# Full-length input buffer in the norm phase, and a new stage order in the output phase's software pipeline

A Trainium2 kernel in raw Bass, reviewed for correctness before it was run.

## The reference

~~~python
import jax, jax.numpy as jnp
from jax import lax
import numpy as np
D_MODEL = 1024
BATCH = 1
SEQ = 512
DEPTH = 2
DEC_BATCH = 1
DEC_SEQ = 1024
PAST_LEN = 128
HEAD_DIM = 64
GRID_W = 64
Q_BLOCK = 128
ROT_DIM = HEAD_DIM // 4
ROPE_THETA = 500000.0
AXIAL_THETA = 10000.0
A_PATTERNS = ((128, 1), (512, 4), (2048, 16))
A_HEADS_PER_GROUP = 4
A_GROUPS = len(A_PATTERNS)
A_WIDTH = A_GROUPS * A_HEADS_PER_GROUP * HEAD_DIM
A_OUT = A_HEADS_PER_GROUP * HEAD_DIM
B_Q_HEADS = 12
B_KV_HEADS = 4
B_Q_WIDTH = B_Q_HEADS * HEAD_DIM
B_KV_WIDTH = B_KV_HEADS * HEAD_DIM
AB_IN = 3 * A_WIDTH + B_Q_WIDTH + 2 * B_KV_WIDTH
AB_OUT = A_OUT + B_Q_WIDTH
C_Q_HEADS = 16
C_KV_HEADS = 4
C_RADIUS = 128
C_Q_WIDTH = C_Q_HEADS * HEAD_DIM
C_KV_WIDTH = C_KV_HEADS * HEAD_DIM
C_IN = C_Q_WIDTH + 2 * C_KV_WIDTH
N_EXPERTS = 16
EXPERT_FF = 1024
CAPACITY_FACTOR = 2
N_EVEN = (DEPTH + 1) // 2
N_ODD = DEPTH // 2
NEG_INF = -1e30
EPS = 1e-6
kernel_name = "hybrid_dilated_axial_sink_ec_encoder"
def rms_norm(x, g):
    xf = x.astype(jnp.float32)
    y = xf * lax.rsqrt(jnp.mean(xf * xf, axis=-1, keepdims=True) + EPS)
    return (y * g.astype(jnp.float32)).astype(x.dtype)
def rope_angles(pos, dim, theta):
    exps = jnp.arange(0, dim, 2, dtype=jnp.float32) / dim
    inv = jnp.power(jnp.float32(theta), -exps)
    ang = pos.astype(jnp.float32)[:, None] * inv[None, :]
    return jnp.cos(ang), jnp.sin(ang)
def apply_rope(x, cos, sin):
    shape = (cos.shape[0],) + (1,) * (x.ndim - 3) + (cos.shape[-1],)
    c = cos.reshape(shape).astype(x.dtype)
    s = sin.reshape(shape).astype(x.dtype)
    half = x.shape[-1] // 2
    x1, x2 = x[..., :half], x[..., half:]
    return jnp.concatenate([x1 * c - x2 * s, x2 * c + x1 * s], axis=-1)
def partial_rope(x, cos, sin):
    return jnp.concatenate([apply_rope(x[..., :ROT_DIM], cos, sin), x[..., ROT_DIM:]], axis=-1)
def banded_attention(q, k, v, radius, sink=None):
    b, n, hkv, g, dh = q.shape
    r = radius
    nb = -(-n // r)
    npad = nb * r
    qp = jnp.pad(q, ((0, 0), (0, npad - n), (0, 0), (0, 0), (0, 0))).reshape(b, nb, r, hkv, g, dh)
    pad_kv = ((0, 0), (r, npad - n + r), (0, 0), (0, 0))
    kp = jnp.pad(k, pad_kv).reshape(b, nb + 2, r, hkv, dh)
    vp = jnp.pad(v, pad_kv).reshape(b, nb + 2, r, hkv, dh)
    kw = jnp.concatenate([kp[:, :-2], kp[:, 1:-1], kp[:, 2:]], axis=2)
    vw = jnp.concatenate([vp[:, :-2], vp[:, 1:-1], vp[:, 2:]], axis=2)
    s = jnp.einsum('bnqhgd,bnkhd->bnhgqk', qp, kw,
                   preferred_element_type=jnp.float32) * (dh ** -0.5)
    blk = jnp.arange(nb)[:, None]
    qpos = blk * r + jnp.arange(r)[None, :]
    kpos = (blk - 1) * r + jnp.arange(3 * r)[None, :]
    kq = kpos[:, None, :]
    valid = (jnp.abs(kq - qpos[:, :, None]) <= r) & (kq >= 0) & (kq < n)
    s = jnp.where(valid[None, :, None, None], s, NEG_INF)
    m = jnp.max(s, axis=-1, keepdims=True)
    if sink is not None:
        sk = sink.astype(jnp.float32)[None, None, :, :, None, None]
        m = jnp.maximum(m, sk)
    e = jnp.exp(s - m)
    den = jnp.sum(e, axis=-1, keepdims=True)
    if sink is not None:
        den = den + jnp.exp(sk - m)
    o = jnp.einsum('bnhgqk,bnkhd->bnqhgd', (e / den).astype(v.dtype), vw)
    lse = (m + jnp.log(den))[..., 0]
    o = o.reshape(b, npad, hkv, g, dh)[:, :n]
    lse = lse.transpose(0, 1, 4, 2, 3).reshape(b, npad, hkv, g)[:, :n]
    return o, lse
def dilated_window_attn(q, k, v, window, dilation):
    b, l, h, dh = q.shape
    n = l // dilation
    def to_sub(t):
        return t.reshape(b, n, dilation, h, dh).transpose(0, 2, 1, 3, 4).reshape(b * dilation, n, h, dh)
    radius = window // (2 * dilation)
    o, lse = banded_attention(to_sub(q)[:, :, :, None, :], to_sub(k), to_sub(v), radius)
    o = o[:, :, :, 0].reshape(b, dilation, n, h, dh).transpose(0, 2, 1, 3, 4).reshape(b, l, h, dh)
    lse = lse[..., 0].reshape(b, dilation, n, h).transpose(0, 2, 1, 3).reshape(b, l, h)
    return o, lse
def dense_block_attention(q, k, v):
    b, l, hkv, g, dh = q.shape
    qb = q.reshape(b, l // Q_BLOCK, Q_BLOCK, hkv, g, dh).transpose(1, 0, 2, 3, 4, 5)
    scale = dh ** -0.5
    def one_block(qi):
        s = jnp.einsum('bqhgd,bkhd->bhgqk', qi, k, preferred_element_type=jnp.float32) * scale
        p = jax.nn.softmax(s, axis=-1)
        return jnp.einsum('bhgqk,bkhd->bqhgd', p.astype(v.dtype), v)
    o = lax.map(one_block, qb)
    return o.transpose(1, 0, 2, 3, 4, 5).reshape(b, l, hkv * g * dh)
def mixer_ab(h, w_in, qn_a, kn_a, qn_b, kn_b, w_out):
    b, l, _ = h.shape
    proj = h @ w_in
    splits = [A_WIDTH, 2 * A_WIDTH, 3 * A_WIDTH, 3 * A_WIDTH + B_Q_WIDTH,
              3 * A_WIDTH + B_Q_WIDTH + B_KV_WIDTH]
    qa, ka, va, qb, kb, vb = jnp.split(proj, splits, axis=-1)
    a_shape = (b, l, A_GROUPS, A_HEADS_PER_GROUP, HEAD_DIM)
    qa = rms_norm(qa.reshape(a_shape), qn_a[:, None, :])
    ka = rms_norm(ka.reshape(a_shape), kn_a[:, None, :])
    va = va.reshape(a_shape)
    cos, sin = rope_angles(jnp.arange(l), ROT_DIM, ROPE_THETA)
    qa = partial_rope(qa, cos, sin)
    ka = partial_rope(ka, cos, sin)
    outs, lses = [], []
    for gi, (window, dil) in enumerate(A_PATTERNS):
        o, lse = dilated_window_attn(qa[:, :, gi], ka[:, :, gi], va[:, :, gi], window, dil)
        outs.append(o)
        lses.append(lse)
    wgt = jax.nn.softmax(jnp.stack(lses, axis=0), axis=0)
    oa = jnp.einsum('gblh,gblhd->blhd', wgt.astype(h.dtype), jnp.stack(outs, axis=0)).reshape(b, l, A_OUT)
    g_b = B_Q_HEADS // B_KV_HEADS
    qb = rms_norm(qb.reshape(b, l, B_KV_HEADS, g_b, HEAD_DIM), qn_b)
    kb = rms_norm(kb.reshape(b, l, B_KV_HEADS, HEAD_DIM), kn_b)
    vb = vb.reshape(b, l, B_KV_HEADS, HEAD_DIM)
    rows = l // GRID_W
    t = jnp.arange(rows * GRID_W)
    half = HEAD_DIM // 2
    cr, sr = rope_angles(t // GRID_W, half, AXIAL_THETA)
    cc, sc = rope_angles(t % GRID_W, half, AXIAL_THETA)
    def axial(x):
        return jnp.concatenate([apply_rope(x[..., :half], cr, sr),
                                apply_rope(x[..., half:], cc, sc)], axis=-1)
    ob = dense_block_attention(axial(qb), axial(kb), vb)
    return jnp.concatenate([oa, ob], axis=-1) @ w_out
def mixer_c(h, w_in, qn, kn, sink, w_out):
    b, l, _ = h.shape
    proj = h @ w_in
    q, k, v = jnp.split(proj, [C_Q_WIDTH, C_Q_WIDTH + C_KV_WIDTH], axis=-1)
    g_c = C_Q_HEADS // C_KV_HEADS
    q = rms_norm(q.reshape(b, l, C_KV_HEADS, g_c, HEAD_DIM), qn)
    k = rms_norm(k.reshape(b, l, C_KV_HEADS, HEAD_DIM), kn)
    v = v.reshape(b, l, C_KV_HEADS, HEAD_DIM)
    cos, sin = rope_angles(jnp.arange(l), ROT_DIM, ROPE_THETA)
    q = partial_rope(q, cos, sin)
    k = partial_rope(k, cos, sin)
    o, _ = banded_attention(q, k, v, C_RADIUS, sink.reshape(C_KV_HEADS, g_c))
    return o.reshape(b, l, C_Q_WIDTH) @ w_out
def expert_choice_moe(h, w_router, w_gate, w_up, w_down):
    b, l, d = h.shape
    t = b * l
    xt = h.reshape(t, d)
    aff = jax.nn.softmax(jnp.matmul(xt, w_router, preferred_element_type=jnp.float32), axis=-1)
    cap = CAPACITY_FACTOR * t // N_EXPERTS
    gates, idx = lax.top_k(aff.T, cap)
    xe = xt[idx]
    hid = jax.nn.silu(jnp.einsum('ecd,edf->ecf', xe, w_gate)) * jnp.einsum('ecd,edf->ecf', xe, w_up)
    ye = jnp.einsum('ecf,efd->ecd', hid, w_down)
    contrib = (gates[..., None] * ye.astype(jnp.float32)).astype(h.dtype).reshape(-1, d)
    y = jnp.zeros_like(xt).at[idx.reshape(-1)].add(contrib)
    return y.reshape(b, l, d)
def encode(x, norm_mix, norm_ffn, w_in_ab, qn_a, kn_a, qn_b, kn_b, w_out_ab,
           w_in_c, qn_c, kn_c, sink_c, w_out_c, w_router, w_gate, w_up, w_down):
    for layer in range(DEPTH):
        h = rms_norm(x, norm_mix[layer])
        j = layer // 2
        if layer % 2 == 0:
            x = x + mixer_ab(h, w_in_ab[j], qn_a[j], kn_a[j], qn_b[j], kn_b[j], w_out_ab[j])
        else:
            x = x + mixer_c(h, w_in_c[j], qn_c[j], kn_c[j], sink_c[j], w_out_c[j])
        h = rms_norm(x, norm_ffn[layer])
        x = x + expert_choice_moe(h, w_router[layer], w_gate[layer], w_up[layer], w_down[layer])
    return x
def setup_inputs(seed: int = 0) -> dict:
    key = jax.random.key(seed)
    ks = jax.random.split(key, 20)
    f32 = jnp.float32
    def nrm(k, shape, scale):
        return jax.random.normal(k, shape, f32) * scale
    def gain(k, shape):
        return 1.0 + 0.05 * jax.random.normal(k, shape, f32)
    return {
        "x_prompt": nrm(ks[0], (BATCH, SEQ, D_MODEL), 1.0),
        "x_sample": nrm(ks[1], (DEC_BATCH, DEC_SEQ, D_MODEL), 1.0),
        "norm_mix": gain(ks[2], (DEPTH, D_MODEL)),
        "norm_ffn": gain(ks[3], (DEPTH, D_MODEL)),
        "w_in_ab": nrm(ks[4], (N_EVEN, D_MODEL, AB_IN), D_MODEL ** -0.5),
        "qn_a": gain(ks[5], (N_EVEN, A_GROUPS, HEAD_DIM)),
        "kn_a": gain(ks[6], (N_EVEN, A_GROUPS, HEAD_DIM)),
        "qn_b": gain(ks[7], (N_EVEN, HEAD_DIM)),
        "kn_b": gain(ks[8], (N_EVEN, HEAD_DIM)),
        "w_out_ab": nrm(ks[9], (N_EVEN, AB_OUT, D_MODEL), AB_OUT ** -0.5),
        "w_in_c": nrm(ks[10], (N_ODD, D_MODEL, C_IN), D_MODEL ** -0.5),
        "qn_c": gain(ks[11], (N_ODD, HEAD_DIM)),
        "kn_c": gain(ks[12], (N_ODD, HEAD_DIM)),
        "sink_c": nrm(ks[13], (N_ODD, C_Q_HEADS), 0.5),
        "w_out_c": nrm(ks[14], (N_ODD, C_Q_WIDTH, D_MODEL), C_Q_WIDTH ** -0.5),
        "w_router": nrm(ks[15], (DEPTH, D_MODEL, N_EXPERTS), D_MODEL ** -0.5),
        "w_gate": nrm(ks[16], (DEPTH, N_EXPERTS, D_MODEL, EXPERT_FF), D_MODEL ** -0.5),
        "w_up": nrm(ks[17], (DEPTH, N_EXPERTS, D_MODEL, EXPERT_FF), D_MODEL ** -0.5),
        "w_down": nrm(ks[18], (DEPTH, N_EXPERTS, EXPERT_FF, D_MODEL), EXPERT_FF ** -0.5),
    }
def reference(x_prompt, x_sample, norm_mix, norm_ffn, w_in_ab, qn_a, kn_a, qn_b, kn_b, w_out_ab,
              w_in_c, qn_c, kn_c, sink_c, w_out_c, w_router, w_gate, w_up, w_down):
    y_prompt = encode(x_prompt, norm_mix, norm_ffn, w_in_ab, qn_a, kn_a, qn_b, kn_b, w_out_ab,
                      w_in_c, qn_c, kn_c, sink_c, w_out_c, w_router, w_gate, w_up, w_down)
    y_sample = encode(x_sample, norm_mix, norm_ffn, w_in_ab, qn_a, kn_a, qn_b, kn_b, w_out_ab,
                      w_in_c, qn_c, kn_c, sink_c, w_out_c, w_router, w_gate, w_up, w_down)
    return (y_prompt, y_sample)
_drawn_inputs = setup_inputs
def setup_inputs(seed=0):
    import zlib
    import numpy as np
    out = dict(_drawn_inputs(seed))
    spreads = {}
    factors = {'norm_mix': 2.91,
     'qn_a': 5.127,
     'kn_a': 5.827,
     'qn_b': 5.88,
     'kn_b': 5.768,
     'qn_c': 5.93,
     'kn_c': 6.644,
     'sink_c': 8.0}
    for name, (base, spread) in spreads.items():
        noise = np.random.default_rng([zlib.crc32(name.encode()), seed]).standard_normal(out[name].shape)
        drawn = base * np.exp(spread * noise) if base else spread * noise
        out[name] = __import__('jax').numpy.asarray(drawn.astype(out[name].dtype))
    for name, factor in factors.items():
        out[name] = (out[name] * factor).astype(out[name].dtype)
    return out
~~~

## The kernel before

This version passed the check below.

Parts that the change does not touch are left out, as marked.

~~~python
from contextlib import ExitStack
import numpy as np
import concourse.bass as bass
from concourse import mybir
F32 = mybir.dt.float32
F32R = mybir.dt.float32r
U32 = mybir.dt.uint32
ALU = mybir.AluOpType
ACT = mybir.ActivationFunctionType
AX = mybir.AxisListType
P = 128
SEQ, DEC_SEQ = 512, 1024
TOK = SEQ + DEC_SEQ
NT = TOK // P
PT = SEQ // P
D = 1024
KD = D // P
HD = 64
GROUPS = 4
B_NQ, C_NQ = 3, 4
A_OUT = 4 * HD
NE, FF = 16, 1024
CAP_P, CAP_S = 2 * SEQ // NE, 2 * DEC_SEQ // NE
CAP = CAP_P + CAP_S
EPS = 1e-6
SCALE = HD ** -0.5
REC = HD + 2
BLK = 4
WQ = 4
STRIDES = {"b": (1, 1), "c": (1, 1), "a1": (1, 1), "a4": (4, 4), "a16": (4, 8)}
def positions(kind):
    tiles = []
    for n, stride in zip((SEQ, DEC_SEQ), STRIDES[kind]):
        tiles.append(np.arange(n).reshape(n // stride, stride).T.reshape(-1, P))
    return np.concatenate(tiles)
def angles(pos, dim, theta):
    exps = np.arange(0, dim, 2, dtype=np.float32) / np.float32(dim)
    inv = np.power(np.float32(theta), -exps).astype(np.float32)
    ang = pos.astype(np.float32)[..., None] * inv
    return np.cos(ang).astype(np.float32), np.sin(ang).astype(np.float32)
def rope_tables():
    part = []
# ... lines 43 to 49 left out
    axial = np.stack([np.concatenate([cr, cr, cc, cc], -1), np.concatenate([-sr, sr, -sc, sc], -1)], 2)
    return np.ascontiguousarray(part), np.ascontiguousarray(axial.transpose(1, 0, 2, 3))
MASKS = {"c": (0, 384), "a": (384, 384), "mod4": (768, 128), "mod2": (896, 128)}
def mask_table():
# ... lines 54 to 56 left out
    parts = [np.where(abs(k - q) <= 128, 0, neg), np.where(abs(k - q) <= 64, 0, neg),
             np.where(q % 4 == own % 4, 0, neg), np.where(q % 2 == own % 2, 0, neg)]
    return np.concatenate(parts, 1).astype(np.float32)
class Phase:
    def __init__(self, nc, state):
# ... lines 62 to 64 left out
    def sb(self, name, shape, dt=F32):
        return self.mem.enter_context(self.nc.sbuf_tensor(f"{name}_{self.state['n']}", shape, dt))
    def psum(self, name, shape):
        return self.mem.enter_context(self.nc.psum_tensor(f"{name}_{self.state['n']}", shape, F32))
    def sem(self, name):
        s = self.sems.enter_context(self.nc.semaphore(f"{name}_{self.state['n']}"))
        self.names.append(s)
        return s
    def pool_dma_sem(self, name):
        return self.state["kept"].enter_context(self.nc.semaphore(f"{name}_{self.state['n']}"))
    def clear_previous(self, eng):
        for s in self.state["old"]:
            eng.sem_clear(s)
# ... lines 78 to 92 left out
def spread(ap, axis, n):
    ap = ap.unsqueeze(axis)
    shape = list(ap.shape)
    shape[axis] = n
    return ap.broadcast_to(shape)
def exact3(eng, out, a, b, start, stop):
    (ah, al), (bh, bl) = a, b
    eng.matmul(out, ah, bh, start=start, stop=False)
    eng.matmul(out, ah, bl, start=False, stop=False)
    return eng.matmul(out, al, bh, start=False, stop=stop)
def pipeline(eng, stages, peel=0):
    deepest = max(lag for _, lag in stages)
    first = min(NT, (max(deepest + 2, peel) + 1) // 2 * 2)
    def step(s, par):
        for stage, lag in stages:
            if not isinstance(s, int) or 0 <= s - lag < NT:
                stage(s - lag, (par - lag) % 2)
    for s in range(first):
        step(s, s % 2)
    if first < NT:
        with eng.Fori(first // 2, NT // 2) as i:
            for b in range(2):
                step(2 * i + b, b)
    for s in range(NT, NT + deepest):
        step(s, s % 2)
def after(eng, sem, n):
    if not isinstance(n, int) or n > 0:
        eng.wait_ge(sem, n)
def dma_turn(n, b):
    return (n // 2 + 1) * 16 if isinstance(n, int) else 8 * (n - b) + 16
def norm_phase(nc, state, x_rows, gain, identity, hT):
    ph = Phase(nc, state)
    hTh, hTl = hT
    xb = ph.sb("xb", [P, 2, D])
    sq = ph.sb("sq", [P, D])
    hb = ph.sb("hb", [P, 2, D])
    gb = ph.sb("gb", [P, D])
    ident = ph.sb("ident", [P, P])
    ss = ph.sb("ss", [P, 2])
    ms = ph.sb("ms", [P, 2])
    rstd = ph.sb("rstd", [P, 2])
    half = ph.sb("half", [P, 1])
    pst = ph.psum("pst", [P, 2, KD, P])
    const_in = ph.sem("const_in")
    x_in = [ph.sem("x_in0"), ph.sem("x_in1")]
    squared, rstd_ready, h_ready = ph.sem("squared"), ph.sem("rstd_ready"), ph.sem("h_ready")
    turned, high_out, low_out = ph.sem("turned"), ph.sem("high_out"), ph.sem("low_out")
    order, tally = ph.sem("pool_order"), ph.sem("tally")
    x_t = x_rows.rearrange("(t p) d -> t p d", p=P)
    def cols(n):
        return slice(n * P, (n + 1) * P) if isinstance(n, int) else bass.ds(n * P, P)
    with nc.Block() as block:
        @block.sync
        def _(sp):
            ph.clear_previous(sp)
            def load(n, b):
                after(sp, h_ready, n - 1)
                sp.dma_start(xb[:, b, :], x_t[n]).then_inc(x_in[b], 16)
                if isinstance(n, int) and n == 0:
                    sp.dma_start(gb[:, :], gain).then_inc(const_in, 16)
                    sp.dma_start(ident[:, :], identity).then_inc(const_in, 16)
            pipeline(sp, [(load, 0)])
        @block.scalar
        def _(act):
            def square(n, b):
                act.wait_ge(x_in[b], dma_turn(n, b))
                after(act, rstd_ready, n - 1)
                after(act, squared, n)
                act.activation(sq[:, :], xb[:, b, :], ACT.Square, accum_out=ss[:, b:b + 1]).then_inc(squared, 1)
            def high(n, b):
                act.wait_ge(turned, n + 1)
                act.copy(hTh[:, :, cols(n)], pst[:, b]).then_inc(high_out, 1)
            pipeline(act, [(square, 0), (high, 1)])
        @block.gpsimd
        def _(pool):
            pool.memset(half[:, :], -0.5).then_inc(order, 1)
            pool.wait_ge(order, 1)
            def root(n, b):
                wait_alone(pool, squared, n + 1, tally)
                pool.tensor_scalar(ms[:, b:b + 1], ss[:, b:b + 1], 1.0 / D, EPS, ALU.mult, ALU.add).then_inc(order, 1)
                pool.wait_ge(order, n + 2)
                after(pool, h_ready, n - 1)
                pool.tensor_tensor(rstd[:, b:b + 1], ms[:, b:b + 1], half[:, :], ALU.pow).then_inc(rstd_ready, 1)
            pipeline(pool, [(root, 0)])
        @block.vector
        def _(dve):
            dve.wait_ge(const_in, 32)
            def scale(n, b):
                dve.wait_ge(rstd_ready, n + 1)
                after(dve, turned, n - 1)
                dve.scalar_tensor_tensor(hb[:, b, :], xb[:, b, :], rstd[:, b:b + 1], gb[:, :],
                                         ALU.mult, ALU.mult).then_inc(h_ready, 1)
            def low(n, b):
                dve.wait_ge(high_out, n + 1)
                dve.tensor_tensor(hTl[:, :, cols(n)], pst[:, b], hTh[:, :, cols(n)].bitcast(F32),
                                  ALU.subtract).then_inc(low_out, 1)
            pipeline(dve, [(scale, 0), (low, 1)])
        @block.tensor
        def _(pe):
            pe.wait_ge(const_in, 32)
            def turn(n, b):
                pe.wait_ge(h_ready, n + 1)
                after(pe, low_out, n - 1)
                for k in range(KD):
                    ins = pe.transpose(pst[:, b, k, :], hb[:, b, k * P:(k + 1) * P], ident[:, :])
                ins.then_inc(turned, 1)
            pipeline(pe, [(turn, 0)])
    ph.close()
def token_tile(row, t, kind):
    g = t >= PT
    stride, first, n, u = STRIDES[kind][g], SEQ * g, (SEQ, DEC_SEQ)[g], t - PT * g
    r, part = divmod(u, n // stride // P)
    by = row[:, first:first + n].rearrange("p (i r) -> p r i", r=stride)
    return by[:, r, part * P:(part + 1) * P]
def segments(kind, nq):
    out = []
    for lo, hi, h in [(0, PT, h) for h in range(nq)] + [(PT, NT, h) for h in range(nq)]:
        for t in range(lo, hi):
            if kind == "b":
                out.append((h, t, lo, hi - lo, None))
                continue
            if kind == "a16":
                out.append((h, t, t, 1, MASKS["mod4" if t < PT else "mod2"][0]))
                continue
            start, end = lo, hi
            if kind == "a4":
                start, end = (t, t + 1) if t < PT else (t - (t - PT) % 2, t - (t - PT) % 2 + 2)
            first, last = max(start, t - 1), min(end, t + 2)
            base = MASKS["c" if kind == "c" else "a"][0]
            out.append((h, t, first, last - first, base + (first - t + 1) * P))
    return out
def plan(kind, nq):
    units, segs = [], segments(kind, nq)
    while segs:
# ... lines 227 to 229 left out
        units.append((take, [blocks[k:k + BLK] for k in range(0, len(blocks), BLK)]))
    return units
def attention_phase(nc, state, name, steps, hT, identity, masks, table, sink=None):
    ph = Phase(nc, state)
    hTh, hTl = hT
    NS = len(steps)
# ... lines 236 to 239 left out
    NC = (nq + 2 * nkv) * HD
    KC = 512 if name == "b" else 3 * P
    W = 64 if name == "b" else 16
    S1, R1 = (2, 16) if name == "b" else (1, 8)
    raw_out = name == "a"
    OC = REC if raw_out else HD
    TC = (nq + 2 * nkv) * P
    plans = [plan(s["kind"], nq) for s in steps]
    AB = 1 if name == "b" else 0
# ... lines 249 to 255 left out
    EARLY = [NT - 2, NT]
    UT, BT, DT, AT, TT = unit0[-1], batch0[-1], dv0[-1], ac0[-1], NT * NS
# ... lines 258 to 264 left out
    half = ph.sb("half", [P, nh])
    sq = ph.sb("sq", [P, 2, nh * HD])
    ss = ph.sb("ss", [P, 2, nh])
    ms = ph.sb("ms", [P, 2, nh])
    rstd = ph.sb("rstd", [P, 2, nh])
    qn = ph.sb("qn", [P, 2, nh * HD])
    qx = ph.sb("qx", [P, 2, nh, W])
    qc = ph.sb("qc", [P, nh, W])
    QS = ph.sb("QS", [P, 2, nq, 2, HD], F32R)
    KS = ph.sb("KS", [P, 2, nkv, 2, 2, HD], F32R)
    qT = ph.sb("qT", [P, nq, TOK], F32R)
    kT = ph.sb("kT", [P, nkv, 2, TOK], F32R)
    V = ph.sb("V", [P, NT, nkv * HD])
# ... lines 278 to 284 left out
    if masks is not None:
        MW = masks.shape[1]
# ... lines 287 to 298 left out
    QC = KD // WQ * NC
# ... lines 300 to 315 left out
    ST = store0[NS]
    NCONST = 2 + NS + (masks is not None) + (sink is not None)
    with nc.Block() as block:
# ... lines 319 to 341 left out
        def _(pool):
            chain = Chain(pool, pool_order)
            PER = (NT * 2 + WQ) * NS
            pool.memset(half[:, :], -0.5).then_inc(half_ready, 1)
            pool.wait_ge(half_ready, 1)
            with pool.Fori(0, turns) as g:
                chain.base, chain.n = g * PER, 0
                for s, st in enumerate(steps):
                    if s == 0:
                        pool.wait_ge(const_in, 16 * NCONST)
                    for t in range(NT):
                        b, n = t % 2, g * TT + s * NT + t
                        wait_alone(pool, summed, n + 1, tally)
                        chain.link(pool.tensor_scalar(ms[:, b, :], ss[:, b, :], 1.0 / HD, EPS, ALU.mult, ALU.add))
                        pool.tensor_tensor(rstd[:, b, :], ms[:, b, :], half[:, :], ALU.pow).then_inc(rstd_ready, 1)
                        wait_alone(pool, normed, n + 1, tally)
                        chain.link(pool.tensor_tensor(qn[:, b, :], qn[:, b, :], gains[:, s, :], ALU.mult))
# ... lines 359 to 375 left out
        def _(act):
# ... lines 377 to 381 left out
            with act.Fori(0, turns) as g:
                for s, st in enumerate(steps):
# ... lines 384 to 405 left out
                    for t in range(NT + 1):
                        b, n = t % 2, g * TT + s * NT + t
                        if t < NT:
                            act.wait_ge(projected, n + 2)
                            if t >= 2:
                                act.wait_ge(summed, n - 1)
                            act.activation(sq[:, b, :], psP[:, b, 0:nh * HD], ACT.Square).then_inc(squared, 1)
                            act.copy(V[:, t, :], psP[:, b, nh * HD:NC]).then_inc(v_out, 1)
                        if t >= 2:
# ... lines 415 to 435 left out
        def _(dve):
# ... lines 437 to 446 left out
            PER = sum(NT * 3 + len(pl) * (1 + (not raw_out) + (sink is not None)) for pl in plans)
            with dve.Fori(0, turns) as g:
                chain.base, chain.n = g * PER, 0
                if sink is not None:
                    dve.wait_ge(exp_done, g * UT + 1)
                    dve.tensor_copy(sinkg[:, :], sinks[:, bass.ds(g * nq, nq)]).then_inc(sink_ready, 1)
                    dve.wait_ge(sink_ready, 2 * g + 1)
                    dve.tensor_scalar(nsink[:, :], sinkg[:, :], -1.0, None, ALU.mult).then_inc(sink_ready, 1)
                    dve.wait_ge(sink_ready, 2 * g + 2)
                for s, st in enumerate(steps):
# ... lines 457 to 503 left out
                    for t in range(NT + 1):
                        b, n = t % 2, g * TT + s * NT + t
                        if t < NT:
                            dve.wait_ge(squared, n + 1)
                            dve.tensor_reduce(ss[:, b, :], sq[:, b, :].rearrange("p (h c) -> p h c", c=HD),
                                              AX.X, ALU.add).then_inc(summed, 1)
                        if t >= 2:
                            k_evict(n - 2, t - 2)
# ... lines 512 to 520 left out
                        if t < NT:
                            dve.wait_ge(rstd_ready, n + 1)
                            dve.wait_ge(v_out, n + 1)
                            dve.tensor_tensor(qn[:, b, :].rearrange("p (h c) -> p h c", c=HD),
                                              psP[:, b, 0:nh * HD].rearrange("p (h c) -> p h c", c=HD),
                                              spread(rstd[:, b, :], 2, HD), ALU.mult).then_inc(normed, 1)
                        if t >= 1:
                            if tt >= 2:
# ... lines 529 to 660 left out
def output_phase(nc, state, o_parts, arec, w_out, x_rows, gain, w_router, identity, y_rows, h_rows, aff):
# ... lines 662 to 665 left out
    wr = ph.sb("wr", [P, KD, NE])
    gb = ph.sb("gb", [P, D])
    ident = ph.sb("ident", [P, P])
    half = ph.sb("half", [P, 1])
    ob = ph.sb("ob", [P, 2, D])
    xb = ph.sb("xb", [P, 2, D])
    yb = ph.sb("yb", [P, 2, D])
    hb = ph.sb("hb", [P, 2, D])
    sq = ph.sb("sq", [P, D])
    oTh = ph.sb("oTh", [P, 2, KD, P], F32R)
    oTl = ph.sb("oTl", [P, 2, KD, P], F32R)
    hT = ph.sb("hT", [P, KD, P])
    ss, ms, rstd = ph.sb("ss", [P, 1]), ph.sb("ms", [P, 1]), ph.sb("rstd", [P, 1])
    lmax, lsum, lrec = ph.sb("lmax", [P, 1]), ph.sb("lsum", [P, 1]), ph.sb("lrec", [P, 1])
    le, la = ph.sb("le", [P, NE]), ph.sb("la", [P, NE])
# ... lines 681 to 692 left out
    w_in = [ph.sem("w_in0"), ph.sem("w_in1")]
    o_in, x_in = [ph.sem("o_in0"), ph.sem("o_in1")], [ph.sem("x_in0"), ph.sem("x_in1")]
    merge_max, merge_exp, merged = ph.sem("merge_max"), ph.sem("merge_exp"), ph.sem("merged")
    turned, oh_out, ol_out = ph.sem("turned"), ph.sem("oh_out"), ph.sem("ol_out")
    multiplied, y_ready, squared = ph.sem("multiplied"), ph.sem("y_ready"), ph.sem("squared")
    rstd_ready, h_ready, h_turned, hT_out = ph.sem("rstd_ready"), ph.sem("h_ready"), ph.sem("h_turned"), ph.sem("hT_out")
    routed, lmax_ready, lexp, aff_ready = ph.sem("routed"), ph.sem("lmax_ready"), ph.sem("lexp"), ph.sem("aff_ready")
    a_turned, a_out = ph.sem("a_turned"), ph.sem("a_out")
# ... lines 701 to 703 left out
    ME = arec is not None
    OIN = len(o_parts) + ME
    MERGE = 6
    tiles = lambda rows: rows.rearrange("(t p) d -> t p d", p=P)
    with nc.Block() as block:
        @block.sync
        def _(sp):
# ... lines 711 to 714 left out
            sp.dma_start(ident[:, :], identity).then_inc(const_in, 16)
            sp.dma_start(gb[:, :], gain).then_inc(const_in, 16)
            sp.dma_start(wr[:, :, :], w_router.rearrange("(k p) e -> p k e", p=P)).then_inc(const_in, 16)
            def other_weights(n, b):
                if isinstance(n, int) and n == 0:
                    for q in range(2, WQ):
                        sp.wait_ge(w_split, q - 1)
                        load_w(q)
                    ph.clear_previous(sp)
            def load_o(n, b):
                after(sp, turned, n - 1)
                for rows, c in o_parts:
                    sp.dma_start(ob[:, b, c:c + rows.shape[1]], tiles(rows)[n]).then_inc(o_in[b], 16)
                if ME:
                    sp.dma_start(rec[:, b].rearrange("p s j c -> p s (j c)"), arec.rearrange("s (t p) c -> t p s c", p=P)[n]).then_inc(o_in[b], 16)
            def load_x(n, b):
                after(sp, y_ready, n - 1)
                sp.dma_start(xb[:, b, :], tiles(x_rows)[n]).then_inc(x_in[b], 16)
            def store(n, b):
                sp.wait_ge(y_ready, n + 1)
                sp.dma_start(tiles(y_rows)[n], yb[:, b, :]).then_inc(y_st[b], 16)
                sp.wait_ge(h_ready, n + 1)
                sp.dma_start(tiles(h_rows)[n], hb[:, b, :]).then_inc(h_st[b], 16)
            pipeline(sp, [(load_o, 0), (other_weights, 0), (load_x, 1), (store, 3)])
            for b in range(2):
                sp.wait_ge(y_st[b], 16 * NT // 2)
                sp.wait_ge(h_st[b], 16 * NT // 2)
        @block.gpsimd
        def _(pool):
            chain = Chain(pool, pool_order)
            chain.link(pool.memset(half[:, :], -0.5))
            def root(n, b):
                wait_alone(pool, squared, n + 1, tally)
                pool.tensor_scalar(ms[:, :], ss[:, :], 1.0 / D, EPS, ALU.mult, ALU.add).then_inc(pool_order, 1)
                pool.wait_ge(pool_order, n + 2)
                pool.tensor_tensor(rstd[:, :], ms[:, :], half[:, :], ALU.pow).then_inc(rstd_ready, 1)
            pipeline(pool, [(root, 0)])
        @block.scalar
        def _(act):
            def merge(n, b):
                act.wait_ge(merge_max, n + 1)
                act.activation(re[:, :, :], rw[:, :, :], ACT.Exp).then_inc(merge_exp, 1)
            def w_high(n, b):
                if isinstance(n, int) and n == 0:
                    for q in range(WQ):
                        act.wait_ge(w_in[q % 2], 16 * (q // 2) + 16)
                        act.copy(wh[:, q * KD // WQ:(q + 1) * KD // WQ, :], wraw[:, q % 2]).then_inc(high_w, 1)
            def o_high(n, b):
                act.wait_ge(turned, n + 1)
                after(act, multiplied, n - 1)
                act.copy(oTh[:, b], ps_t[:, :, :]).then_inc(oh_out, 1)
            def affinity(n, b):
                act.wait_ge(lmax_ready, n + 1)
                act.activation(le[:, :], ps_l[:, 0:NE], ACT.Exp, bias=lmax[:, :], scale=1.0,
                               accum_out=lsum[:, :]).then_inc(lexp, 1)
            def square(n, b):
                act.wait_ge(y_ready, n + 1)
                after(act, squared, n)
                act.activation(sq[:, :], yb[:, b, :], ACT.Square, accum_out=ss[:, :]).then_inc(squared, 1)
            def h_out(n, b):
                act.wait_ge(h_turned, n + 1)
                after(act, routed, n)
                act.copy(hT[:, :, :], ps_h[:, :, :]).then_inc(hT_out, 1)
            pipeline(act, [(merge, 0)] * ME + [(w_high, 0), (o_high, 1), (affinity, 4), (square, 2), (h_out, 3)])
        @block.vector
        def _(dve):
            dve.memset(aff, 0.0).then_inc(a_out, 1)
            dve.wait_ge(a_out, 1)
            dve.memset(aff[0:NE, SEQ:DEC_SEQ], -1.0).then_inc(a_out, 1)
            dve.wait_ge(const_in, 48)
            def merge(n, b):
                chain = Chain(dve, merge_order, n * MERGE)
                dve.wait_ge(o_in[b], OIN * dma_turn(n, b))
                nb, dn = (rec[:, b, :, :, HD + x].rearrange("p s j -> p j s") for x in range(2))
                chain.link(dve.tensor_reduce(nmin[:, :], nb, AX.X, ALU.min))
                dve.tensor_tensor(rw[:, :, :], spread(nmin[:, :], 2, 3), nb, ALU.subtract).then_inc(merge_max, 1)
                dve.wait_ge(merge_exp, n + 1)
                chain.link(dve.tensor_tensor(rd[:, :, :], re[:, :, :], dn, ALU.mult))
                chain.link(dve.tensor_reduce(rs[:, :], rd[:, :, :], AX.X, ALU.add))
                chain.link(dve.reciprocal(ri[:, :], rs[:, :]))
                chain.link(dve.tensor_tensor(rn[:, :, :], re[:, :, :], spread(ri[:, :], 2, 3), ALU.mult))
                chain.link(dve.tensor_tensor(rp[:, :, :, :], rec[:, b, :, :, 0:HD].rearrange("p s j c -> p j s c"), spread(rn[:, :, :], 3, HD), ALU.mult))
                dve.tensor_reduce(ob[:, b, 0:A_OUT].rearrange("p (j c) -> p j c", j=4),
                                  rp[:, :, :, :].rearrange("p j s c -> p j c s"), AX.X, ALU.add).then_inc(merged, 1)
            def w_low(n, b):
                if isinstance(n, int) and n == 0:
                    for q in range(WQ):
                        ks = slice(q * KD // WQ, (q + 1) * KD // WQ)
                        dve.wait_ge(high_w, q + 1)
                        dve.tensor_tensor(wl[:, ks, :], wraw[:, q % 2], wh[:, ks, :].bitcast(F32),
                                          ALU.subtract).then_inc(w_split, 1)
            def o_low(n, b):
                dve.wait_ge(oh_out, n + 1)
                dve.tensor_tensor(oTl[:, b], ps_t[:, :, :], oTh[:, b].bitcast(F32), ALU.subtract).then_inc(ol_out, 1)
            def affinity(n, b):
                dve.wait_ge(routed, n + 1)
                dve.tensor_reduce(lmax[:, :], ps_l[:, 0:NE], AX.X, ALU.max, negate=True).then_inc(lmax_ready, 1)
                dve.wait_ge(lexp, n + 1)
                dve.reciprocal(lrec[:, :], lsum[:, :]).then_inc(recip_order, 1)
                dve.wait_ge(recip_order, n + 1)
                after(dve, a_turned, n)
                dve.tensor_scalar(la[:, :], le[:, :], lrec[:, :], None, ALU.mult).then_inc(aff_ready, 1)
            def aff_out(n, b):
                dve.wait_ge(a_turned, n + 1)
                r0, t = (0, n) if isinstance(n, int) and n < PT else (32, n - PT)
                dve.tensor_copy(aff[r0:r0 + NE, bass.ds(t * P, P)], ps_a[0:NE, 0:P]).then_inc(a_out, 1)
            def add(n, b):
                dve.wait_ge(multiplied, n + 1)
                dve.wait_ge(x_in[b], dma_turn(n, b))
                after(dve, y_st[b], dma_turn(n - 2, b) if not isinstance(n, int) or n >= 2 else 0)
                dve.tensor_tensor(yb[:, b, :], ps_y[:, :], xb[:, b, :], ALU.add).then_inc(y_ready, 1)
            def scale(n, b):
                dve.wait_ge(rstd_ready, n + 1)
                after(dve, h_st[b], dma_turn(n - 2, b) if not isinstance(n, int) or n >= 2 else 0)
                dve.scalar_tensor_tensor(hb[:, b, :], yb[:, b, :], rstd[:, :], gb[:, :], ALU.mult, ALU.mult)\
                   .then_inc(h_ready, 1)
            pipeline(dve, [(merge, 0)] * ME + [(w_low, 0), (o_low, 1), (affinity, 4), (aff_out, 5), (add, 2), (scale, 2)],
                     peel=PT + 5)
        @block.tensor
        def _(pe):
            pe.wait_ge(const_in, 48)
            def turn_o(n, b):
                if ME:
                    pe.wait_ge(merged, n + 1)
                else:
                    pe.wait_ge(o_in[b], OIN * dma_turn(n, b))
                after(pe, ol_out, n)
                for k in range(KD):
                    ins = pe.transpose(ps_t[:, k, :], ob[:, b, k * P:(k + 1) * P], ident[:, :])
                ins.then_inc(turned, 1)
            def multiply(n, b):
                pe.wait_ge(ol_out, n + 1)
                if isinstance(n, int) and n == 0:
                    pe.wait_ge(w_split, WQ)
                after(pe, y_ready, n)
                for c in range(2):
                    for k in range(KD):
                        cs = slice(c * 512, c * 512 + 512)
                        ins = exact3(pe, ps_y[:, cs], (oTh[:, b, k, :], oTl[:, b, k, :]), (wh[:, k, cs], wl[:, k, cs]),
                                     k == 0, k == KD - 1)
                ins.then_inc(multiplied, 1)
            def turn_h(n, b):
                pe.wait_ge(h_ready, n + 1)
                after(pe, hT_out, n)
                for k in range(KD):
                    ins = pe.transpose(ps_h[:, k, :], hb[:, b, k * P:(k + 1) * P], ident[:, :])
                ins.then_inc(h_turned, 1)
            def route(n, b):
                pe.wait_ge(hT_out, n + 1)
                after(pe, lexp, n)
                for k in range(KD):
                    ins = pe.matmul(ps_l[:, 0:NE], hT[:, k, :], wr[:, k, :], start=(k == 0), stop=(k == KD - 1))
                ins.then_inc(routed, 1)
            def turn_a(n, b):
                pe.wait_ge(aff_ready, n + 1)
                after(pe, a_out, n + 2)
                pe.transpose(ps_a[0:NE, 0:P], la[:, :], ident[:, :]).then_inc(a_turned, 1)
            pipeline(pe, [(turn_o, 1), (route, 4), (turn_a, 5), (multiply, 2), (turn_h, 3)])
    ph.close()
def topk_phase(nc, state, aff, identity, idx, gate):
    ph = Phase(nc, state)
    ident = ph.sb("ident", [P, P])
    best = ph.sb("best", [64, CAP_S])
    at = ph.sb("at", [64, CAP_S], U32)
    atf = ph.sb("atf", [64, CAP_S])
    ps = ph.psum("ps", [P, 2, 64])
    const_in, order, ready, turned = ph.sem("const_in"), ph.sem("dve_order"), ph.sem("ready"), ph.sem("turned")
    R = 32 + NE
    with nc.Block() as block:
        @block.sync
        def _(sp):
            ph.clear_previous(sp)
            sp.dma_start(ident[:, :], identity).then_inc(const_in, 16)
        @block.vector
        def _(dve):
            chain = Chain(dve, order)
            dve.memset(best[:, :], 0.0)
            chain.link(dve.memset(atf[:, :], 0.0))
            for r in range(CAP_S // 8):
                e8 = slice(8 * r, 8 * r + 8)
                chain.link(dve.max(best[0:R, e8], aff))
                dve.max_index(at[0:R, e8], best[0:R, e8], aff)
                chain.link(dve.match_replace(aff, best[0:R, e8], aff, -1.0))
            dve.tensor_copy(atf[0:NE, 0:CAP_P], at[0:NE, 0:CAP_P])
            dve.tensor_scalar(atf[32:R, :], at[32:R, :], float(SEQ), None, ALU.add).then_inc(ready, 1)
            dve.wait_ge(turned, 1)
            dve.tensor_copy(gate, ps[:, 0, :])
# ... lines 902 to 909 left out
RAW, SPL, LOOK, FC = 6, 4, 3, 256
def expert_phase(nc, state, w_gate, w_up, w_down, identity, idx, gate, h_rows, y_rows):
    ph = Phase(nc, state)
    NCH = FF // FC
    FB = FC // P
    chunks = [x for c in range(NCH) for x in (("g", c), ("u", c))] + [("d", c) for c in range(NCH)]
    N = len(chunks)
# ... lines 917 to 936 left out
    w_in = [ph.sem(f"w_in{s}") for s in range(RAW)]
    w_high, w_low, used = ph.sem("w_high"), ph.sem("w_low"), ph.sem("used")
    second_out, summed, added = ph.sem("second_out"), ph.sem("summed"), ph.sem("added")
    silu_done, hid_done, h_high, h_low = ph.sem("silu_done"), ph.sem("hid_done"), ph.sem("h_high"), ph.sem("h_low")
# ... lines 941 to 944 left out
    XB = 3
    def x_slices(h, n):
        return xT[:, 4 * n:4 * n + 4, h, 0:CAP_S] if n < 2 else xT[:, :, h, CAP_S:CAP]
    def x_psum(n):
        return ps_t[:, n % 2, :].rearrange("p (k c) -> p k c", k=4 if n < 2 else 8)
    def banks(kind, c):
        return {"g": ps_g, "u": ps_u, "d": (ps_y, ps_g, ps_u)[c % 3]}[kind]
    def column_half(ps, h):
        return ps[:, :, h * CAP:(h + 1) * CAP]
    with nc.Block() as block:
        @block.sync
        def _(sp):
            ph.clear_previous(sp)
            sp.dma_start(ident[:, :], identity).then_inc(const_in, 16)
            with sp.Fori(0, NE) as e:
                for j, (kind, c) in enumerate(chunks):
                    w = {"g": w_gate, "u": w_up, "d": w_down}[kind]
                    sp.wait_ge(w_low, e * N + j + 1)
                    sp.dma_start(raw[:, j % RAW], w[e].rearrange("(k p) f -> p k f", p=P)[:, :, c * FC:(c + 1) * FC])\
                      .then_inc(w_in[j % RAW], 16)
        @block.gpsimd
        def _(pool):
            def gather(e, n):
                if not isinstance(n, int):
                    wait_alone(pool, x_turned, n * XB, tally)
                pool.tensor_copy(take_s[:, :], idx[:, bass.ds(e + 32, 1)])
                pool.tensor_copy(take_p[:, :], idx[0:CAP_P, bass.ds(e, 1)]).then_inc(pool_order, 1)
                wait_alone(pool, pool_order, 1 if isinstance(n, int) else 2 * n, tally)
                pool.indirect_dma_start(xs[:, :], None, h_rows, bass.IndirectOffsetOnAxis(ap=take_s[:, 0:1], axis=0))\
                    .then_inc(xs_in, 16)
                pool.indirect_dma_start(xp[:, :], None, h_rows, bass.IndirectOffsetOnAxis(ap=take_p[:, 0:1], axis=0))\
                    .then_inc(xp_in, 16)
            def add(e):
                wait_alone(pool, scaled, NCH * (e + 1) + 1, tally)
                pool.tensor_copy(put_s[:, :], idx[:, bass.ds(e + 32, 1)])
                pool.tensor_copy(put_p[:, :], idx[0:CAP_P, bass.ds(e, 1)]).then_inc(pool_order, 1)
                wait_alone(pool, pool_order, 2 * e + 3 if not isinstance(e, int) else 2 * NE, tally)
                pool.indirect_dma_start(y_rows, bass.IndirectOffsetOnAxis(ap=put_s[:, 0:1], axis=0), cs[:, :], None,
                                        compute_op=ALU.add).then_inc(s_added, 16)
                pool.indirect_dma_start(y_rows, bass.IndirectOffsetOnAxis(ap=put_p[:, 0:1], axis=0), cp[:, :], None,
                                        compute_op=ALU.add).then_inc(p_added, 16)
                wait_alone(pool, s_added, 16 * e + 16, tally)
                wait_alone(pool, p_added, 16 * e + 16, tally)
# ... lines 988 to 990 left out
            with pool.Fori(0, NE - 1) as e:
                gather(e + 1, e + 1)
                add(e)
            add(NE - 1)
        def split_at(j):
            return (j + LOOK) % N, (j + LOOK) // N
        @block.scalar
        def _(act):
            def high(e, j):
                q = e * N + j
                act.wait_ge(w_in[j % RAW], (e * (N // RAW) + j // RAW) * 16 + 16)
                act.wait_ge(used, q + 1)
                act.copy(wh[:, j % SPL], raw[:, j % RAW]).then_inc(w_high, 1)
            def x_out(e, batches=range(XB)):
                for n in batches:
# ... lines 1006 to 1034 left out
        def _(dve):
            def low(e, j):
                dve.wait_ge(w_high, e * N + j + 1)
                dve.tensor_tensor(wl[:, j % SPL], raw[:, j % RAW], wh[:, j % SPL].bitcast(F32), ALU.subtract)\
                   .then_inc(w_low, 1)
            def x_out(e, batches=range(XB)):
                for n in batches:
                    dve.wait_ge(x_high, e * XB + n + 1)
                    dve.tensor_tensor(x_slices(1, n), x_psum(n), x_slices(0, n).bitcast(F32), ALU.subtract)\
                       .then_inc(x_low, 1)
            def scale(e, c):
                dve.wait_ge(y_turned, e * NCH + c + 1)
                if c == 0:
# ... lines 1048 to 1050 left out
                dve.tensor_scalar(cp[:, c * FC:(c + 1) * FC], ps_t[0:CAP_P, s, FC:2 * FC],
                                  gate[0:CAP_P, bass.ds(e, 1)], None, ALU.mult).then_inc(scaled, 1)
            def expert(e, last):
                for j, (kind, c) in enumerate(chunks):
# ... lines 1055 to 1061 left out
                    dve.wait_ge(second_out, e * N + j + 1)
                    dve.tensor_tensor(total, column_half(ps, 0), second[:, j % 2], ALU.add).then_inc(summed, 1)
                    if kind == "u":
                        dve.wait_ge(summed, e * N + j + 3)
# ... lines 1066 to 1088 left out
        def _(pe):
# ... lines 1090 to 1115 left out
            def expert(e, last):
                last_[0] = last
                pe.wait_ge(x_low, e * XB + XB)
                for j, (kind, c) in enumerate(chunks):
                    pe.wait_ge(w_low, e * N + j + 1 + RAW)
                    pe.wait_ge(summed, e * N + j + (0 if kind == "d" else 1))
                    ps = banks(kind, c)
# ... lines 1123 to 1154 left out
def encoder(nc, a, stop=99):
    dram = lambda name, shape: nc.dram_tensor(name, shape, F32, kind="Internal").ap()
# ... lines 1157 to 1176 left out
    with ExitStack() as ctx:
        state = {"n": 0, "old": [], "stack": None, "kept": ctx}
        idx = ctx.enter_context(nc.sbuf_tensor("idx", [P, 64], U32))
        gate = ctx.enter_context(nc.sbuf_tensor("gate", [P, 64], F32))
        def moe(layer, o_parts, rec, w_out, x_in):
            with nc.sbuf_tensor(f"aff{layer}", [32 + NE, DEC_SEQ], F32) as aff:
# ... lines 1183 to 1188 left out
        with nc.sbuf_tensor("hTh", [P, KD, TOK], F32R) as hTh, nc.sbuf_tensor("hTl", [P, KD, TOK], F32R) as hTl:
# ... lines 1190 to 1200 left out
        with nc.sbuf_tensor("hTh1", [P, KD, TOK], F32R) as hTh, nc.sbuf_tensor("hTl1", [P, KD, TOK], F32R) as hTl:
# ... lines 1202 to 1235 left out
def kernel(**inputs):
# ... lines 1237 to 1240 left out
    aps = {k[3:]: nc.dram_tensor(k, v.shape, F32, kind="ExternalInput").ap() for k, v in arrays.items()}
    aps["y"] = nc.dram_tensor("out_y", (TOK, D), F32, kind="ExternalOutput").ap()
# ... lines 1243 to 1246 left out
~~~

## The change

The norm phase keeps all twelve token tiles of x in SBUF, so that its loads no longer wait for tiles to be consumed; each load waits only for the previous one on the same semaphore. Clearing the previous phase's semaphores moves behind the loads, off the critical path. In the output phase the stages on ScalarE, VectorE and TensorE are reordered so that the projection, residual and norm work of newer tiles is issued before the router work of older ones. The copy of the transposed affinities is placed one step later, and the peel grows to match.

~~~diff
--- before.py
+++ after.py
@@ -122,9 +122,9 @@
     return (n // 2 + 1) * 16 if isinstance(n, int) else 8 * (n - b) + 16
 def norm_phase(nc, state, x_rows, gain, identity, hT):
     ph = Phase(nc, state)
     hTh, hTl = hT
-    xb = ph.sb("xb", [P, 2, D])
+    xb = ph.sb("xb", [P, NT * D])
     sq = ph.sb("sq", [P, D])
     hb = ph.sb("hb", [P, 2, D])
     gb = ph.sb("gb", [P, D])
     ident = ph.sb("ident", [P, P])
@@ -140,26 +140,29 @@
     order, tally = ph.sem("pool_order"), ph.sem("tally")
     x_t = x_rows.rearrange("(t p) d -> t p d", p=P)
     def cols(n):
         return slice(n * P, (n + 1) * P) if isinstance(n, int) else bass.ds(n * P, P)
+    def x_tile(n):
+        return xb[:, n * D:(n + 1) * D] if isinstance(n, int) else xb[:, bass.ds(n * D, D)]
     with nc.Block() as block:
         @block.sync
         def _(sp):
-            ph.clear_previous(sp)
             def load(n, b):
-                after(sp, h_ready, n - 1)
-                sp.dma_start(xb[:, b, :], x_t[n]).then_inc(x_in[b], 16)
+                if not isinstance(n, int) or n >= 2:
+                    sp.wait_ge(x_in[b], dma_turn(n - 2, b))
+                sp.dma_start(x_tile(n), x_t[n]).then_inc(x_in[b], 16)
                 if isinstance(n, int) and n == 0:
                     sp.dma_start(gb[:, :], gain).then_inc(const_in, 16)
                     sp.dma_start(ident[:, :], identity).then_inc(const_in, 16)
             pipeline(sp, [(load, 0)])
+            ph.clear_previous(sp)
         @block.scalar
         def _(act):
             def square(n, b):
                 act.wait_ge(x_in[b], dma_turn(n, b))
                 after(act, rstd_ready, n - 1)
                 after(act, squared, n)
-                act.activation(sq[:, :], xb[:, b, :], ACT.Square, accum_out=ss[:, b:b + 1]).then_inc(squared, 1)
+                act.activation(sq[:, :], x_tile(n), ACT.Square, accum_out=ss[:, b:b + 1]).then_inc(squared, 1)
             def high(n, b):
                 act.wait_ge(turned, n + 1)
                 act.copy(hTh[:, :, cols(n)], pst[:, b]).then_inc(high_out, 1)
             pipeline(act, [(square, 0), (high, 1)])
@@ -179,9 +182,9 @@
             dve.wait_ge(const_in, 32)
             def scale(n, b):
                 dve.wait_ge(rstd_ready, n + 1)
                 after(dve, turned, n - 1)
-                dve.scalar_tensor_tensor(hb[:, b, :], xb[:, b, :], rstd[:, b:b + 1], gb[:, :],
+                dve.scalar_tensor_tensor(hb[:, b, :], x_tile(n), rstd[:, b:b + 1], gb[:, :],
                                          ALU.mult, ALU.mult).then_inc(h_ready, 1)
             def low(n, b):
                 dve.wait_ge(high_out, n + 1)
                 dve.tensor_tensor(hTl[:, :, cols(n)], pst[:, b], hTh[:, :, cols(n)].bitcast(F32),
@@ -774,9 +777,9 @@
             def h_out(n, b):
                 act.wait_ge(h_turned, n + 1)
                 after(act, routed, n)
                 act.copy(hT[:, :, :], ps_h[:, :, :]).then_inc(hT_out, 1)
-            pipeline(act, [(merge, 0)] * ME + [(w_high, 0), (o_high, 1), (affinity, 4), (square, 2), (h_out, 3)])
+            pipeline(act, [(merge, 0)] * ME + [(w_high, 0), (o_high, 1), (square, 2), (h_out, 3), (affinity, 4)])
         @block.vector
         def _(dve):
             dve.memset(aff, 0.0).then_inc(a_out, 1)
             dve.wait_ge(a_out, 1)
@@ -827,10 +830,10 @@
                 dve.wait_ge(rstd_ready, n + 1)
                 after(dve, h_st[b], dma_turn(n - 2, b) if not isinstance(n, int) or n >= 2 else 0)
                 dve.scalar_tensor_tensor(hb[:, b, :], yb[:, b, :], rstd[:, :], gb[:, :], ALU.mult, ALU.mult)\
                    .then_inc(h_ready, 1)
-            pipeline(dve, [(merge, 0)] * ME + [(w_low, 0), (o_low, 1), (affinity, 4), (aff_out, 5), (add, 2), (scale, 2)],
-                     peel=PT + 5)
+            pipeline(dve, [(merge, 0)] * ME + [(w_low, 0), (o_low, 1), (add, 2), (scale, 2), (affinity, 4), (aff_out, 6)],
+                     peel=PT + 6)
         @block.tensor
         def _(pe):
             pe.wait_ge(const_in, 48)
             def turn_o(n, b):
@@ -868,9 +871,9 @@
             def turn_a(n, b):
                 pe.wait_ge(aff_ready, n + 1)
                 after(pe, a_out, n + 2)
                 pe.transpose(ps_a[0:NE, 0:P], la[:, :], ident[:, :]).then_inc(a_turned, 1)
-            pipeline(pe, [(turn_o, 1), (route, 4), (turn_a, 5), (multiply, 2), (turn_h, 3)])
+            pipeline(pe, [(turn_o, 1), (multiply, 2), (turn_h, 3), (route, 4), (turn_a, 5)])
     ph.close()
 def topk_phase(nc, state, aff, identity, idx, gate):
     ph = Phase(nc, state)
     ident = ph.sb("ident", [P, P])
~~~

## The check

The check is the build for the chip, then a run in the instruction-level simulator with its race detector on. The run must end, and the outputs must be finite and agree with the reference within bounds. The ways it can end:

A. it passes
B. a data race: two accesses to the same memory (SBUF, PSUM or DRAM) that nothing orders, a PSUM bank conflict among them
C. a semaphore race: a wait that different increments can meet, or an increment or clear that is not ordered with a wait and can change what the wait sees
D. deadlock or hang: instructions wait on each other for ever, whether the build finds the cycle, the simulator stops, or the run times out
E. NaN or inf turns up in an output or on the way
F. wrong values: finite, but they differ from the reference by more than the check allows
G. a read of memory that was never written or still holds another tile's data, or an access out of bounds
H. the build refuses the kernel: no space, an operand or instruction that the hardware rules do not allow, or a check of the builder such as low-precision accumulation
I. the chip stops the program with an error

## The review, before the run

**Norm phase, space.** `xb` is now 12 × 1024 fp32, which is 48 KiB per partition. With `hTh` and `hTl` (48 KiB each), `sq`, `hb`, `gb` and `ident`, the total is about 161 KiB. The Trainium skill's SBUF page gives about 208 KiB usable, so this fits. The last tile ends at 11·1024 + 1024 = 12288, inside the buffer.

**Norm phase, loads.** Every tile has its own slot, so no WAR hazard remains on `xb`. `sp.wait_ge(x_in[b], dma_turn(n - 2, b))` gives 8·(2i−2)+16 = 16i in the loop. For n = 2 that is 16, so load 0 has landed before load 2 starts. One DMA is in flight per semaphore, so ScalarE's `dma_turn(n, b)` cannot be met by a mixture of increments.

**Norm phase, buffers the old load wait might have protected.**
- `ss` and `ms` are covered by `after(act, rstd_ready, n - 1)`.
- `rstd` is covered by `after(pool, h_ready, n - 1)`.
- `hb` is covered by `after(dve, turned, n - 1)`.
- `pst` is covered by `after(pe, low_out, n - 1)`.

**Moved clear.** It touches only the previous phase's semaphores and still lies inside the block. The output phase already clears late. Safe.

**Output phase, peel.** With lag 6 and `peel=PT + 6`, ten steps are peeled. The dynamic loop starts at aff_out(4), so row base 32 is right for it. Safe.

**Output phase, projection and norm chain.** At step s, TensorE runs turn_o(s−1), multiply(s−2), turn_h(s−3), route(s−4), turn_a(s−5). The inputs of the first four come from step s−1, or from turn_o/o_high/o_low of the preceding step. `h_out(s-3)` waits for route(s−4), which TensorE reaches after turn_h(s−3) without needing h_out(s−3). add(s−2), square(s−2), root and scale(s−2) follow multiply(s−2). No cycle here.

**Output phase, router tail: the least trusted place.** `la` and `ps_a` are single buffers, and three waits tie them together:
- VectorE affinity(n) has `after(dve, a_turned, n)`, so turn_a(n−1) must be complete before `la` is overwritten.
- TensorE turn_a(n) has `after(pe, a_out, n + 2)`. The two memsets supply 2, so aff_out(n−1) must be complete before `ps_a` is overwritten.
- VectorE aff_out(n) has `dve.wait_ge(a_turned, n + 1)`.

So affinity(n) needs turn_a(n−1), which needs aff_out(n−2). On VectorE's in-order stream, aff_out(n−2) must therefore come before affinity(n).

Under the old lags, affinity(n) ran in step n+4 and aff_out(n−2) in step n+3, which was in order. Now `(affinity, 4), (aff_out, 6)` puts both in step n+4, with affinity first.

In numbers, VectorE's step 6 is merge(6), o_low(5), add(4), scale(4), affinity(2), aff_out(0):
- affinity(0) waits for `a_turned` ≥ 0, which `after` skips. affinity(1) in step 5 needs 1, and turn_a(0) supplies it because `a_out` is already 2.
- affinity(2) needs `a_turned` ≥ 2, so it needs turn_a(1).
- turn_a(1) needs `a_out` ≥ 3, and only aff_out(0) can raise it from 2 to 3.
- aff_out(0) is the very next stage on VectorE, behind the blocked wait.

VectorE waits for TensorE at `a_turned` = 1, and TensorE waits for VectorE at `a_out` = 2. No other engine increments either semaphore. ScalarE then stops waiting for VectorE, and Pool and SP starve. This does not depend on timing, and it happens in layer 0's output phase. Leaving aff_out at lag 5, or placing it at lag 6 ahead of affinity, would close the gap. So would double buffering `la` with the matching wait relaxed.

**Numerics and layouts.** The arithmetic is unchanged.

Chances: A 3%, B 2%, C 2%, D 89%, E 0.5%, F 1%, G 0.5%, H 1.5%, I 0.5%.

Forecast: D

## The result

The version deadlocked.

~~~text
DeadlockException: Deadlock detected!
simulate(): machine quiescent with 19 timeline(s) still parked — deadlock:
  core 0 I-18930: parked on SemWait { wait: SyncWait { sync_type: semaphore, id: 191, ant_name: Some("turned_4"), wait_mode: sem_ge_reg, wait_value: None, wait_reg: Some("SP_tmp_8924") }, receive_overhead_ns: 0 }
  core 0 I-9033: parked on SemWait { wait: SyncWait { sync_type: semaphore, id: 196, ant_name: Some("squared_4"), wait_mode: sem_ge_reg, wait_value: None, wait_reg: Some("Pool_tmp_9028") }, receive_overhead_ns: 8 }
  core 0 I-9130: parked on SemWait { wait: SyncWait { sync_type: semaphore, id: 188, ant_name: Some("merge_max_4"), wait_mode: sem_ge_reg, wait_value: None, wait_reg: Some("Activation_tmp_9127") }, receive_overhead_ns: 8 }
  core 0 I-9132: parked on DeviceAcquire { device: Engine { engine: Activation, component: WAIT_STAGE }, role: OTHER, parts: DeviceParts { mask: 65535, mode: 0 } }
  core 0 I-9358: parked on SemWait { wait: SyncWait { sync_type: semaphore, id: 205, ant_name: Some("a_turned_4"), wait_mode: sem_ge_imm, wait_value: Some(2), wait_reg: None }, receive_overhead_ns: 7 }
  core 0 I-9360: parked on DeviceAcquire { device: Engine { engine: DVE, component: WAIT_STAGE }, role: OTHER, parts: DeviceParts { mask: 65535, mode: 0 } }
  core 0 I-9362: parked on DeviceAcquire { device: Engine { engine: DVE, component: WAIT_STAGE }, role: OTHER, parts: DeviceParts { mask: 65535, mode: 0 } }
  core 0 I-9364: parked on DeviceAcquire { device: Engine { engine: DVE, component: WAIT_STAGE }, role: OTHER, parts: DeviceParts { mask: 65535, mode: 0 } }
  core 0 I-9366: parked on DeviceAcquire { device: Engine { engine: DVE, component: WAIT_STAGE }, role: OTHER, parts: DeviceParts { mask: 65535, mode: 0 } }
  core 0 I-9368: parked on DeviceAcquire { device: Engine { engine: DVE, component: WAIT_STAGE }, role: OTHER, parts: DeviceParts { mask: 65535, mode: 0 } }
  core 0 I-9370: parked on DeviceAcquire { device: Engine { engine: DVE, component: WAIT_STAGE }, role: OTHER, parts: DeviceParts { mask: 65535, mode: 0 } }
  core 0 I-9372: parked on DeviceAcquire { device: Engine { engine: DVE, component: WAIT_STAGE }, role: OTHER, parts: DeviceParts { mask: 65535, mode: 0 } }
  core 0 I-9374: parked on DeviceAcquire { device: Engine { engine: DVE, component: WAIT_STAGE }, role: OTHER, parts: DeviceParts { mask: 65535, mode: 0 } }
  core 0 I-9979: parked on DeviceAcquire { device: Engine { engine: PE, component: WAIT_STAGE }, role: OTHER, parts: DeviceParts { mask: 65535,
~~~

## The repair

A later version passed the same check. Against the failing version:

~~~diff
--- before.py
+++ after.py
@@ -825,19 +825,19 @@
                 dve.wait_ge(multiplied, n + 1)
                 dve.wait_ge(x_in[b], dma_turn(n, b))
                 after(dve, y_st[b], dma_turn(n - 2, b) if not isinstance(n, int) or n >= 2 else 0)
                 dve.tensor_tensor(yb[:, b, :], ps_y[:, :], xb[:, b, :], ALU.add).then_inc(y_ready, 1)
             def scale(n, b):
                 dve.wait_ge(rstd_ready, n + 1)
                 after(dve, h_st[b], dma_turn(n - 2, b) if not isinstance(n, int) or n >= 2 else 0)
                 dve.scalar_tensor_tensor(hb[:, b, :], yb[:, b, :], rstd[:, :], gb[:, :], ALU.mult, ALU.mult)\
                    .then_inc(h_ready, 1)
-            pipeline(dve, [(merge, 0)] * ME + [(w_low, 0), (o_low, 1), (add, 2), (scale, 2), (affinity, 4), (aff_out, 6)],
+            pipeline(dve, [(merge, 0)] * ME + [(w_low, 0), (o_low, 1), (add, 2), (scale, 2), (aff_out, 6), (affinity, 4)],
                      peel=PT + 6)
         @block.tensor
         def _(pe):
             pe.wait_ge(const_in, 48)
             def turn_o(n, b):
                 if ME:
                     pe.wait_ge(merged, n + 1)
                 else:
                     pe.wait_ge(o_in[b], OIN * dma_turn(n, b))
~~~

## Why

**The fault.** On VectorE the stage list now ends `(affinity, 4), (aff_out, 6)`. At step s, `affinity(s-4)` is issued before `aff_out(s-6)`, so `aff_out(n-2)` comes directly behind `affinity(n)` in one in-order stream.

`la` and `ps_a` are single buffers, and three waits link them:
- `affinity(n)` has `after(dve, a_turned, n)`, so it needs `turn_a(n-1)`.
- `turn_a(n)` has `after(pe, a_out, n + 2)`. The two memsets of `aff` supply 2, so it needs `aff_out(n-1)`.
- `aff_out(n)` has `dve.wait_ge(a_turned, n + 1)`, and it raises `a_out`.

So `affinity(n)` needs `turn_a(n-1)`, which needs `aff_out(n-2)`. The changed order places that behind `affinity(n)`.

**The order of events.**
1. In step 4 VectorE runs `affinity(0)`, whose wait on 0 is skipped.
2. In step 5 `affinity(1)` needs `a_turned` at 1. TensorE's `turn_a(0)` needs `a_out` at 2, which the memsets gave, so it passes.
3. In step 6 VectorE's order is `merge(6)`, `o_low(5)`, `add(4)`, `scale(4)`, `affinity(2)`, `aff_out(0)`. `affinity(2)` waits for `a_turned` at 2.
4. TensorE's step 6 ends with `turn_a(1)`, which waits for `a_out` at 3.
5. Only `aff_out(0)` can raise `a_out` to 3, and it stands behind `affinity(2)`.

VectorE therefore holds what TensorE needs and waits on TensorE, which waits on it.

**The message.** It prints `ant_name: Some("a_turned_4")` with `wait_value: Some(2)`, an immediate. Two waits have that value: `affinity(2)` in step 6 and `aff_out(1)` in step 7. `affinity(2)` comes first, and anything that let it pass would let the other pass too, so it is the parked one. An immediate also fits, since VectorE peels steps 0 to 9. The DVE rows on `WAIT_STAGE` queue behind it.

The other rows follow from the count:
- ScalarE, past `affinity(2)`, would next wait on `merge_max` for `merge(7)`.
- Pool would wait on `squared` for tile 5, because `square(5)` belongs to ScalarE's step 7.
- SP would wait on `turned` for `load_o(8)`, which needs 7 where six turns are done.

Those three values sit in registers that the text does not print.

**The repair.** Only the VectorE list changes: `(aff_out, 6), (affinity, 4)`. Step n+4 now issues `aff_out(n-2)` before `affinity(n)`. `aff_out(n-2)` needs only `turn_a(n-2)`, from TensorE's step n+3. It then frees `turn_a(n-1)`, on which `affinity(n)` waits. The waits and buffers are unchanged, so this removes the cycle and does not hide it.

**Lines without a part.** The passing version keeps the full-length `xb`, the moved `clear_previous`, the new ScalarE and TensorE lists, lag 6 and `peel=PT + 6`. Lag 6 is harmless once `aff_out` stands first.

**Not settled.** The tool text breaks off inside a PE row, so TensorE's wait on `a_out` is inferred from the code.

## On a chip

It would hang a chip as well: the cycle lies in the issue order and the semaphore values, so no timing avoids it, and the run would end in a timeout. This rests on the code and on the Trainium skill's "Debugging Trainium Hangs" page, which names an unsatisfiable set of semaphore waits as a cause of kernel hangs; nothing was run on a chip.

## The review in hindsight

The review named the cause and chose the right letter. The deciding step was to chain the three waits into one requirement on a single engine, "aff_out(n−2) must therefore come before affinity(n)", and to compare it with the old and new lags. Under lag 5 `aff_out(n-2)` fell in step n+3; under lag 6 it falls in step n+4, behind `affinity(n)`.

Counting the first trips then gave `affinity(2)` blocked with `a_turned` at 1, which matches the printed wait value of 2. The review also listed moving `aff_out` ahead of `affinity` at lag 6 as a cure, and the later version did exactly that and passed. For its other two suggestions, lag 5 in the new list and double buffering, no run is shown.

It found the norm phase safe, and the passing version keeps that part unchanged.

## What to carry to other kernels

When the lag or the order of stages in a software pipeline changes, write each reuse wait as "stage A of tile n needs stage B of tile n−k", following it through the other engine until it returns to the first. Then check that B is issued before A in that engine's stream. With single buffers one extra step of lag can use up all the slack, and at equal steps the order within the list decides. Count the first few trips with the initial semaphore values, because the opening trips can pass on credit from the memsets.
